# A change to a kernel

A Trainium2 kernel in Tile for eight cores. Each change is traced through the code before it is run; then its result is given, and at the end why.

## The inputs

From the reference program:

~~~python
D_MODEL = 1024
BATCH = 1
SEQ = 256
DEPTH = 2
N_A_LAYERS = DEPTH // 2
N_B_LAYERS = DEPTH - N_A_LAYERS
N_DENSE = (DEPTH + 1) // 2
N_MOE = DEPTH // 2
HEAD_DIM = 64
N_HEADS = D_MODEL // HEAD_DIM
LORA_DECAY = 64
LORA_ICLR = 64
LORA_VRES = 32
LORA_GATE = 160
GN_EPS = 64e-5
LN_EPS = 1e-5
MOBA_BLOCK = 256
MOBA_TOPK = 3
QUERY_CHUNK = 64
D_FF = 2816
N_EXPERTS = 8
TOP_K_EXPERTS = 2
D_FF_EXPERT = 3584
DEEPNORM_ALPHA = (2.0 * DEPTH) ** 0.25
DEEPNORM_BETA = (8.0 * DEPTH) ** -0.25
kernel_name = 'rwkv7_moba_yoco_deepnorm_moe'
~~~

The reference program's inputs, by name, type and shape, before any split over the cores:

~~~text
x: bfloat16 [1, 256, 1024]
rwkv_mu: bfloat16 [1, 6, 1024]
rwkv_w_rkv: bfloat16 [1, 3, 1024, 1024]
rwkv_w_out: bfloat16 [1, 1024, 1024]
rwkv_decay_w0: bfloat16 [1, 1024]
rwkv_decay_w1: bfloat16 [1, 1024, 64]
rwkv_decay_w2: bfloat16 [1, 64, 1024]
rwkv_iclr_a0: bfloat16 [1, 1024]
rwkv_iclr_a1: bfloat16 [1, 1024, 64]
rwkv_iclr_a2: bfloat16 [1, 64, 1024]
rwkv_vres_v0: bfloat16 [0, 1024]
rwkv_vres_v1: bfloat16 [0, 1024, 32]
rwkv_vres_v2: bfloat16 [0, 32, 1024]
rwkv_gate_g1: bfloat16 [1, 1024, 160]
rwkv_gate_g2: bfloat16 [1, 160, 1024]
rwkv_k_k: bfloat16 [1, 1024]
rwkv_k_a: bfloat16 [1, 1024]
rwkv_r_k: bfloat16 [1, 16, 64]
rwkv_gn_g: bfloat16 [1, 1024]
rwkv_gn_b: bfloat16 [1, 1024]
moba_w_k: bfloat16 [1024, 1024]
moba_w_v: bfloat16 [1024, 1024]
moba_w_q: bfloat16 [1, 1024, 1024]
moba_w_o: bfloat16 [1, 1024, 1024]
ffn_w_gate: bfloat16 [1, 1024, 2816]
ffn_w_up: bfloat16 [1, 1024, 2816]
ffn_w_down: bfloat16 [1, 2816, 1024]
moe_router: bfloat16 [1, 1024, 8]
moe_w_gate: bfloat16 [1, 8, 1024, 3584]
moe_w_up: bfloat16 [1, 8, 1024, 3584]
moe_w_down: bfloat16 [1, 8, 3584, 1024]
ln_g: bfloat16 [2, 2, 1024]
ln_b: bfloat16 [2, 2, 1024]
~~~

## The kernel

This version passes the check below. Parts that the changes do not touch are left out, as marked.

~~~python
import concourse.bass as bass
from concourse import mybir
BF = mybir.dt.bfloat16
F32 = mybir.dt.float32
A = mybir.AluOpType
AF = mybir.ActivationFunctionType
AX = mybir.AxisListType
GROUPS = [list(range(8))]
ALPHA = 4.0 ** 0.25
KAPPA = 0.6065306597126334 / 2.0
GN_EPS = 64e-5
# ... lines 12 to 18 stand in the diff
def input_shard_spec():
    return {
        "rwkv_w_rkv": (None, None, None, C8),
        "rwkv_w_out": (None, None, C8),
        "rwkv_decay_w0": (None, C8),
        "rwkv_decay_w2": (None, None, C8),
        "rwkv_iclr_a0": (None, C8),
        "rwkv_iclr_a2": (None, None, C8),
        "rwkv_gate_g2": (None, None, C8),
# ... lines 28 to 45 left out
def kernel(tc, ins, outs):
    try:
        _kernel(tc, ins, outs)
    except Done:
        pass
def _kernel(tc, ins, outs):
    nc = tc.nc
    V, S, G, T = nc.vector, nc.scalar, nc.gpsimd, nc.tensor
    out = outs[0]
    pid_sp = nc.sync.partition_id()
    pid_g = nc.gpsimd.partition_id()
    def dump(name, ap):
        if DBG == name:
            shp = ap.shape
            n = shp[-1]
# ... lines 61 to 152 stand in the diff
        wout = sb([128, 8, 128], BF, pool=mp)
        nc.sync.dma_start(out=wout[:], in_=ins["rwkv_w_out"][0].rearrange("(k p) f -> p k f", p=128))
        wfg = sb([128, 8, 352], BF, pool=mp)
# ... lines 156 to 161 stand in the diff
        wqkv = sb([128, 3, 8, 128], BF, pool=mp)
        for c, nm in enumerate(["moba_w_q", "moba_w_k", "moba_w_v"]):
            src = ins[nm][0] if nm == "moba_w_q" else ins[nm][:, :]
            nc.sync.dma_start(out=wqkv[:, c], in_=src.rearrange("(k p) f -> p k f", p=128))
        wo = sb([128, 8, 128], BF, pool=mp)
        nc.sync.dma_start(out=wo[:], in_=ins["moba_w_o"][0].rearrange("(k p) f -> p k f", p=128))
# ... lines 168 to 178 stand in the diff
        chunks = []
        pools = {}
        def load_chunk(i, pool=None):
            pool = pool or moe1
            tag, bufs = ("w1", N1) if pool is moe1 else ("w2", N2)
            uid[0] += 1
            if i < 28:
                w = pool.tile([128, 8, 256], BF, name=f"w{uid[0]}", tag=tag, bufs=bufs)
                c = (i // 2) * 256
                src = ins["moe_w_gate" if i % 2 == 0 else "moe_w_up"][0, 0, :, c:c + 256].rearrange("(k p) f -> p k f", p=128)
            else:
                w = pool.tile([128, 2, 1024], BF, name=f"w{uid[0]}", tag=tag, bufs=bufs)
                c = (i - 28) * 256
                src = ins["moe_w_down"][0, 0, c:c + 256, :].rearrange("(k p) f -> p k f", p=128)
            return w, nc.sync.dma_start(out=w[:], in_=src)
        def load_chunks(n, after=None):
            for _ in range(n):
                i = len(chunks)
                w, dma = load_chunk(i, moe2 if N1 <= i < N1 + N2 else None)
                chunks.append(w)
# ... lines 199 to 251 stand in the diff
        V.tensor_copy(hl[64:128, :], p1[64:128, :])
        pzw = psum([128, 256])
        T.matmul(pzw[:], lhsT=wa2[0:64, :], rhs=hl[0:64, :], start=True, stop=True)
        pza = psum([128, 256])
        T.matmul(pza[:], lhsT=wa2[64:128, :], rhs=hl[64:128, :], start=True, stop=True)
        thw = sb([128, 256])
# ... lines 258 to 276 stand in the diff
        cb = sb([128, 8])
        cmid = cs[:, 0:256].rearrange("p (c i) -> p c i", c=2)[:, :, 64]
        V.tensor_scalar(cb[:, 0:2], cmid, KAPPA, None, A.mult)
        V.tensor_scalar(cb[:, 2:4], cmid, -KAPPA, None, A.mult)
        V.tensor_tensor(cb[:, 4:5], cs[:, 64:65], cs[:, 192:193], A.subtract)
        ea = sb([128, 2, 132])
        en = sb([128, 2, 128])
        for c in range(2):
            S.activation(ea[:, c, 0:129], cs[:, 128 * c:128 * c + 129], AF.Exp, bias=cb[:, c:c + 1], scale=-KAPPA)
# ... lines 286 to 459 stand in the diff
            dst = sb([128, 8, 256], BF, name=name)
            with tc.collective(replica_groups=GROUPS, shared_outs=[dst[:]], sems=1) as cc:
                (recv,) = cc.sems
                inc = cc.remote_dma_broadcast_einops(dst[:], src[:], remote_sem=recv, repeat="R P F -> S P R F")
                cc.wait_inc(recv, inc, acquire=[dst[:]])
            return dst
        def alltoall(src, name):
            dst = sb([128, 8, 256], BF, name=name)
            with tc.collective(replica_groups=GROUPS, shared_outs=[dst[:]], sems=1) as cc:
                (recv,) = cc.sems
                inc = cc.remote_dma_broadcast_einops(dst[:], src[:], remote_sem=recv, rearrange="R P S F -> S P R F")
                cc.wait_inc(recv, inc, acquire=[dst[:]])
            return dst
        def weight_rows(parts, idx):
            n = sum(w.shape[-1] for w in parts(0))
            pw = psum([2, n])
            o = 0
            for j, w0 in enumerate(parts(0)):
                m = w0.shape[-1]
                for k in range(8):
                    T.matmul(pw[:, o:o + m], lhsT=gbc[:, idx, k], rhs=parts(k)[j], start=(k == 0), stop=(k == 7))
                o += m
            rows = sb([2, n], BF)
            S.copy(rows[:], pw[:])
            return rows
        def norm_exchange(p, ho, hog, idx, own=True):
            zg = sb([128, 256], BF, name="zb")
            V.scalar_tensor_tensor(zg[:], p[:], col(119 + idx), hog[:], A.mult, A.add)
            z = sb([128, 256], name="z")
            V.scalar_tensor_tensor(z[:], ho[:], ALPHA, p[:], A.mult, A.add)
            zb = sb([128, 2, 256], BF, name="sqz")
            S.copy(zb[:, 0], z[:])
            S.activation(zb[:, 1], z[:], AF.Square)
            za = sb([128, 8, 256], BF, name="za")
            pst = psum([128, 4])
            for q in range(2):
                for t in range(2):
                    T.matmul(pst[:, 2 * q + t:2 * q + t + 1], lhsT=zb[:, q, t * 128:(t + 1) * 128], rhs=ones[:, 0:1], start=True, stop=True)
# ... lines 498 to 500 left out
            with tc.collective(replica_groups=GROUPS, shared_outs=[za[:], sta[:]], sems=2) as cc:
                r1, r2 = cc.sems
                i1 = cc.remote_dma_broadcast_einops(za[:], zg[:], remote_sem=r1, repeat="R P F -> S P R F")
                i2 = cc.remote_dma_broadcast_einops(sta[:], st[:], remote_sem=r2, repeat="R P F -> S P R F")
                cc.wait_inc(r1, i1, acquire=[za[:]])
                cc.wait_inc(r2, i2, acquire=[sta[:]])
            red = sb([128, 4])
            V.tensor_reduce(red[:], sta[:].rearrange("p s q -> p q s"), AX.X, A.add)
# ... lines 509 to 511 left out
            V.tensor_scalar(m2[:, 2:4], red[:, 2:4], 1.0 / 1024, LN_EPS, A.mult, A.add)
            V.tensor_tensor(m2[:, 0:2], cf[:, 0:2], cf[:, 0:2], A.mult)
            V.tensor_tensor(cf[:, 2:4], m2[:, 2:4], m2[:, 0:2], A.subtract)
            G.tensor_tensor(cf[:, 4:6], cf[:, 2:4], mhalf[:, 0:2], A.pow)
# ... lines 516 to 519 left out
            for t in range(2):
                T.matmul(p2[:, t * 128:(t + 1) * 128], lhsT=cb[:, t], rhs=ident[:], start=True, stop=True)
            rows = sb([2, 256], BF)
            V.tensor_copy(rows[:], p2[:])
            if not own:
                return za, rows, cf, cb, None, None
# ... lines 526 to 528 left out
            for t in range(2):
                T.matmul(pb[:, t * 128:(t + 1) * 128], lhsT=rsb[:, t:t + 1].broadcast_to([128, 128]), rhs=ident[:], start=True, stop=True)
            rb = sb([128, 256], BF, name="rb")
            S.copy(rb[:], pb[:])
            def finish():
                po_ = psum([128, 256])
                T.matmul(po_[:], lhsT=gbo[:, idx], rhs=rows[:], start=True, stop=True)
                t_ = sb([128, 256], name="fth")
                V.scalar_tensor_tensor(t_[:], z[:], col(119 + idx), po_[:], A.mult, A.add)
                hn = sb([128, 256], name="ho")
                G.tensor_tensor(hn[:], t_[:], rb[:], A.mult)
                hg = sb([128, 256], name="hog")
                G.tensor_scalar(hg[:], hn[:], ag[:, idx + 1:idx + 2], None, A.mult)
                return hn, hg
            return za, rows, cf, cb, rb, finish
        def own_proj(w, src):
            p = psum([128, 256])
            for k in range(8):
                T.matmul(p[:], lhsT=w[:, k], rhs=src[:, k], start=(k == 0), stop=(k == 7))
            return p
        def silu_mul(dst, g, u, shape):
            th = sb(shape, name="th")
            S.activation(th[:], g, AF.Tanh, scale=0.5)
            sg = sb(shape, name="sg")
            V.scalar_tensor_tensor(sg[:], th[:], 1.0, g, A.add, A.mult)
            V.scalar_tensor_tensor(dst, sg[:], 0.5, u, A.mult, A.mult)
        def zeroed(shape):
            p = psum([128, shape[1]])
            T.matmul(p[0:shape[0]], lhsT=zrow[0:1, 0:shape[0]], rhs=zrow[0:1, 0:shape[1]], start=True, stop=False)
            return p[:]
        ya = broadcast(yf, "ga")
        hog0 = sb([128, 256], name="hog")
        G.tensor_scalar(hog0[:], xo[:], ag[:, 0:1], None, A.mult)
# ... lines 562 to 566 left out
        z1, rows, cf, cb_, rb, finish = norm_exchange(p1_, xo, hog0, 0)
# ... lines 568 to 570 left out
        for f in range(3):
            for q, (w, w2) in enumerate(((wfg, w2g), (wfu, w2u))):
                fs = slice(f * 128, f * 128 + fw[f])
# ... lines 574 to 578 left out
        for f in range(3):
            m = fw[f]
            gs = sb([128, 256], BF, name="gs")
            V.tensor_tensor(gs[0:m], pf[f][0][0:m], rb[0:m], A.mult)
            th = sb([128, 256], BF, name="fsg")
            S.activation(th[0:m], gs[0:m], AF.Tanh, scale=0.5)
            us = sb([128, 256], BF, name="us")
            V.tensor_tensor(us[0:m], pf[f][1][0:m], rb[0:m], A.mult)
            V.scalar_tensor_tensor(us[0:m], gs[0:m], 0.5, us[0:m], A.mult, A.mult)
            V.scalar_tensor_tensor(act[0:m, f], th[0:m], 1.0, us[0:m], A.add, A.mult)
        h1o, h1g = finish()
        part = sb([128, 8, 256], BF, name="part")
        for d in range(8):
            pd = psum([128, 256])
            for f in range(3):
                m = fw[f]
                T.matmul(pd[:], lhsT=wfd[0:m, f, d * 128:(d + 1) * 128], rhs=act[0:m, f], start=(f == 0), stop=(f == 2))
            if d % 2 == 0:
                V.tensor_copy(part[:, d], pd[:])
            else:
                S.copy(part[:, d], pd[:])
        def reduce8(part):
            rcv = alltoall(part, "ga")
            p = psum([128, 256])
            for r in range(8):
                T.matmul(p[:], lhsT=ident[:], rhs=rcv[:, r], start=(r == 0), stop=(r == 7))
            return p
        z2, rows, cf, cb_, rb, finish = norm_exchange(reduce8(part), h1o, h1g, 1)
# ... lines 607 to 613 left out
        for t in range(2):
            ts = slice(t * 128, (t + 1) * 128)
# ... lines 616 to 619 left out
        V.scalar_tensor_tensor(qT[:], pq_[:], 0.125, rb[:], A.mult, A.mult)
        kT = sb([128, 256], BF)
        V.tensor_tensor(kT[:], pk_[:], rb[:], A.mult)
        Va = sb([128, 2, 128], BF)
        for t in range(2):
            S.activation(Va[:, t], pv_[t][:], AF.Copy, scale=cf[:, 4 + t:5 + t])
        po = psum([128, 256])
        HP = [slice(0, 64), slice(64, 128)]
        pSs, pes, pTs = [], [], []
        for hp in HP:
            pS = psum([128, 384])
            T.matmul(pS[:, 0:128], lhsT=qT[hp, 0:128], rhs=kT[hp, 0:128], start=True, stop=False)
            T.matmul(pS[:, 0:128], lhsT=ident[:], rhs=negm[:], start=False, stop=True)
            T.matmul(pS[:, 128:384], lhsT=qT[hp, 128:256], rhs=kT[hp, :], start=True, stop=False)
            T.matmul(pS[:, 256:384], lhsT=ident[:], rhs=negm[:], start=False, stop=True)
            pSs.append(pS)
        for pS in pSs:
            nm = sb([128, 2])
            V.tensor_reduce(nm[:, 0:1], pS[:, 0:128], AX.X, A.max, negate=True)
# ... lines 639 to 655 left out
        for hp, pT in zip(HP, pTs):
# ... lines 657 to 663 left out
        z3, rows, cf, cb_, rb, finish = norm_exchange(own_proj(wo, oa), h2o, h2g, 2)
        pl = [psum([128, 16]) for t in range(2)]
# ... lines 666 to 670 left out
        h3k = sb([128, 2, 1024], BF, name="h3k")
        for t in range(2):
            pt = psum([128, 8, 128], BF)
# ... lines 674 to 706 left out
        part2 = sb([128, 8, 256], BF, name="part")
        actm = sb([128, 28, CAP], BF)
        def moe_pass(off, get_gu, get_d, first):
            P = sb([128, 2, CAP], BF, name="P")
            PG = sb([128, 2, CAP], BF, name="PG")
# ... lines 712 to 716 left out
            rw = sb([2, CAP], BF, name="rw")
            V.tensor_copy(rw[:], prw[:])
            pxs = [psum([128, 4, CAP]) for _ in range(2)]
            xs = sb([128, 8, CAP], BF, name="xs")
            for hf in range(2):
                for d in range(4):
                    for t in range(2):
                        kk = hf * 4 + d
# ... lines 725 to 743 left out
            PGT = sb([128, 256], BF, name="PGT")
# ... lines 745 to 752 left out
            ys = sb([128, 8, CAP], BF, name="ys")
            V.tensor_copy(ys[:, 0:4], py_[0][:])
            S.copy(ys[:, 4:8], py_[1][:])
            pyt = psum([128, 8, 128], BF)
            for d in range(8):
                T.transpose(pyt[0:CAP, d], ys[:, d], ident[:])
            yt = sb([128, 8, 128], BF, name="yt")
            V.tensor_copy(yt[0:CAP, 0:4], pyt[0:CAP, 0:4])
            S.copy(yt[0:CAP, 4:8], pyt[0:CAP, 4:8])
            for d in range(4):
                pd = psum([128, 2, 256])
                for e in range(2):
                    T.matmul(pd[:, e], lhsT=yt[0:CAP, 2 * d + e], rhs=PGT[0:CAP], start=True, stop=True)
                dst = part2[:, 2 * d:2 * d + 2]
# ... lines 767 to 781 left out
        z4, rows, cf, cb_, rb, finish = norm_exchange(reduce8(part2), h3o, h3g, 3, own=False)
        ob4 = sb([128, 2, 1024], BF, name="h3k")
# ... lines 784 to 798 left out
~~~

## The check

Each version is built for the chip and then run in the instruction-level simulator with its race detector on. The run must end, and the outputs must be finite and agree with the reference within bounds. A version can fail by a data race, a semaphore race, a deadlock, NaN or inf, wrong values, a read of memory that it has not written, or a refusal by the build. The simulator fills memory that was never written with NaN and refuses most reads of bytes that still belong to an earlier tile. Tile gives a tile its slot at its first write; tiles of one tag take their slots in the order in which the code first writes them, while other ready work may be reordered; a deadlock over slots is found when the kernel is built.

## Change 1, to the kernel above

~~~diff
--- before.py
+++ after.py
@@ -12,7 +12,7 @@
 LN_EPS = 1e-5
 C8 = ("core_a", "core_b", "hbm")
 DBG = None
-BUFS = {"za": 1, "zc": 1, "hT": 1, "part": 1, "ga": 1, "P": 1, "PG": 1, "xs": 1, "PGT": 1, "ys": 1, "yt": 1, "th": 2, "sg": 2, "h3k": 1, "Pn": 2, "PTn": 2, "Xn": 2, "Q": 1, "TT": 1, "zb": 1, "sqz": 1, "rb": 1, "ho": 2, "z": 1, "fth": 1, "fsg": 2, "gs": 2, "us": 2, "hog": 2, "rw": 1}
+BUFS = {"za": 1, "zc": 1, "hT": 1, "part": 1, "ga": 1, "P": 1, "PG": 1, "xs": 1, "PGT": 1, "ys": 1, "yt": 1, "th": 2, "sg": 2, "h3k": 1, "PP": 4, "Xn": 4, "Q": 2, "TT": 2, "zb": 1, "sqz": 1, "rb": 1, "ho": 2, "z": 1, "fth": 1, "fsg": 2, "gs": 2, "us": 2, "hog": 2, "rw": 1}
 CAP = 96
 N1, N2 = 19, 10
 SYNC = mybir.DependencyInfo(mybir.DependencyClass.Sync, mybir.DependencyReason.DATA)
@@ -61,92 +61,37 @@
             nc.gpsimd.dma_start(out=out[0, 0:shp[0], 0:n], in_=ap)
             raise Done()
     from contextlib import ExitStack
-    with tc.sbuf_pool(name="main", bufs=1) as mp, tc.sbuf_pool(name="moe1", bufs=1) as moe1, tc.psum_pool(name="ps", bufs=8) as psp, ExitStack() as late:
+    with tc.sbuf_pool(name="main", bufs=1) as mp, tc.sbuf_pool(name="moe1", bufs=1) as moe1, ExitStack() as late:
         uid = [0]
         early = ExitStack()
         cur = [early.enter_context(tc.sbuf_pool(name="rwkv", bufs=1))]
+        psp = [early.enter_context(tc.psum_pool(name="pse", bufs=1))]
+        NPS = {"ps": 5, "bg": 3}
         def sb(shape, dtype=F32, pool=None, name=None):
             uid[0] += 1
             nm = f"{name or 't'}{uid[0]}"
             tag = name if name in BUFS else nm
             return (pool or cur[0]).tile(shape, dtype, name=nm, tag=tag, bufs=BUFS.get(name, 1))
-        def psum(shape, dtype=F32):
-            return psp.tile(shape, dtype, name="ps", tag="ps")
-        ident = sb([128, 128], BF, pool=mp)
-        G.memset(ident[:], 1.0)
-        G.affine_select(ident[:], ident[:], [[1, 128]], A.is_equal, 0.0, base=0, channel_multiplier=-1)
-        blk = sb([128, 128], BF, pool=mp)
-        V.memset(blk[:], 0.0)
-        V.memset(blk[0:64, 0:64], 1.0)
-        V.memset(blk[64:128, 64:128], 1.0)
-        cmat = sb([128, 128], BF)
-        V.scalar_tensor_tensor(cmat[:], blk[:], -1.0 / 64, ident[:], A.mult, A.add)
-        ones = sb([128, 128], BF, pool=mp)
-        V.memset(ones[:], 1.0)
-        mask_t = sb([128, 2, 256], BF)
-        G.memset(mask_t[:], 1.0)
-        for q in range(2):
-            G.affine_select(mask_t[:, q, 0:128], mask_t[:, q, 0:128], [[1, 128]], A.is_gt, 0.0, base=0, channel_multiplier=-1)
-            G.affine_select(mask_t[:, q, 128:256], mask_t[:, q, 128:256], [[1, 128]], A.is_ge, 0.0, base=0, channel_multiplier=-1)
-        m32 = sb([128, 128], BF)
-        V.memset(m32[:], 0.0)
-        m64 = sb([128, 128], BF)
-        V.memset(m64[:], 0.0)
-        m128 = sb([128, 128], BF)
-        V.memset(m128[:], 0.0)
-        for q in range(4):
-            V.memset(m32[32 * q:32 * q + 32, 32 * q:32 * q + 32], 1.0)
-        m32u = sb([128, 128], BF)
-        G.affine_select(m32u[:], m32[:], [[1, 128]], A.is_gt, 0.0, base=0, channel_multiplier=-1)
-        m32l = sb([128, 128], BF)
-        G.affine_select(m32l[:], m32[:], [[-1, 128]], A.is_gt, 0.0, base=0, channel_multiplier=1)
-        V.memset(m64[32:64, 0:32], 1.0)
-        V.memset(m64[96:128, 64:96], 1.0)
-        V.memset(m128[64:128, 0:64], 1.0)
-        tri = sb([128, 128], BF, pool=mp)
-        V.tensor_copy(tri[:], mask_t[:, 0, 0:128])
-        iota_i = sb([128, 3 * CAP], mybir.dt.int32)
-        G.iota(iota_i[:], pattern=[[1, 3 * CAP]], base=0, channel_multiplier=0)
-        iota = sb([128, 3 * CAP], F32, pool=mp)
-        G.tensor_copy(iota[:], iota_i[:])
-        zrow = sb([1, 512], BF, pool=mp)
-        V.memset(zrow[:], 0.0)
-        mhalf = sb([128, 4], F32, pool=mp)
-        V.memset(mhalf[:], -0.5)
-        zero1 = sb([128, 1], F32, pool=mp)
-        V.memset(zero1[:], 0.0)
-        epsg = sb([128, 1], F32, pool=mp)
-        V.memset(epsg[:], GN_EPS)
-        epsl = sb([128, 1], F32, pool=mp)
-        V.memset(epsl[:], LN_EPS)
-        onesf = sb([128, 256], F32)
-        V.memset(onesf[:], 1.0)
-        negm = sb([128, 128], BF, pool=mp)
-        G.memset(negm[:], 0.0)
-        G.affine_select(negm[:], negm[:], [[-1, 128]], A.is_ge, -1e30, base=0, channel_multiplier=1)
-        vec = sb([128, 128], BF)
-        V.memset(vec[96:128, :], 0.0)
+        def psum(shape, dtype=F32, tag="ps"):
+            return psp[0].tile(shape, dtype, name="ps", tag=tag, bufs=NPS[tag])
         xin = sb([128, 2, 1024], BF)
-        nc.sync.dma_start(out=xin[:, 0, :], in_=ins["x"][0, 0:128, :])
-        nc.scalar.dma_start(out=xin[:, 1, :], in_=ins["x"][0, 128:256, :])
-        nc.scalar.dma_start(out=vec[0:48, :], in_=ins["rwkv_mu"][0].rearrange("c (k p) -> (c k) p", p=128))
-        nc.scalar.dma_start(out=vec[48:80, :], in_=ins["ln_g"].rearrange("l s (k p) -> (l s k) p", p=128))
-        nc.scalar.dma_start(out=vec[80:112, :], in_=ins["ln_b"].rearrange("l s (k p) -> (l s k) p", p=128))
+        for t in range(2):
+            nc.sync.dma_start(out=xin[:, t, :], in_=ins["x"][0, t * 128:(t + 1) * 128, :])
+        vecA = sb([56, 128], BF)
+        nc.scalar.dma_start(out=vecA[0:48, :], in_=ins["rwkv_mu"][0].rearrange("c (k p) -> (c k) p", p=128))
         for i, nm in enumerate(["rwkv_decay_w0", "rwkv_iclr_a0", "rwkv_k_k", "rwkv_k_a", "rwkv_r_k", "rwkv_gn_g", "rwkv_gn_b"]):
             src = ins[nm][:, :] if nm != "rwkv_r_k" else ins[nm].rearrange("a h n -> a (h n)")
-            nc.gpsimd.dma_start(out=vec[112 + i:113 + i, :], in_=src)
-        nc.sync.dma_start(out=vec[119:123, :], in_=ins["ln_g"][:, :, bass.ds(pid_sp * 128, 128)].rearrange("l s p -> (l s) p"))
-        nc.sync.dma_start(out=vec[123:127, :], in_=ins["ln_b"][:, :, bass.ds(pid_sp * 128, 128)].rearrange("l s p -> (l s) p"))
+            nc.scalar.dma_start(out=vecA[48 + i:49 + i, :], in_=src)
         wl = sb([128, 8, 288], BF)
         nc.sync.dma_start(out=wl[:, :, 0:64], in_=ins["rwkv_decay_w1"][0].rearrange("(k p) f -> p k f", p=128))
         nc.sync.dma_start(out=wl[:, :, 64:128], in_=ins["rwkv_iclr_a1"][0].rearrange("(k p) f -> p k f", p=128))
-        nc.sync.dma_start(out=wl[:, :, 128:288], in_=ins["rwkv_gate_g1"][0].rearrange("(k p) f -> p k f", p=128))
         wrkv = sb([128, 3, 8, 128], BF)
-        for c in range(3):
-            nc.sync.dma_start(out=wrkv[:, c], in_=ins["rwkv_w_rkv"][0, c].rearrange("(k p) f -> p k f", p=128))
         wa2 = sb([128, 128], BF)
         nc.sync.dma_start(out=wa2[0:64, :], in_=ins["rwkv_decay_w2"][0])
         nc.sync.dma_start(out=wa2[64:128, :], in_=ins["rwkv_iclr_a2"][0])
+        for c in (1, 0, 2):
+            nc.sync.dma_start(out=wrkv[:, c], in_=ins["rwkv_w_rkv"][0, c].rearrange("(k p) f -> p k f", p=128))
+        nc.sync.dma_start(out=wl[:, :, 128:288], in_=ins["rwkv_gate_g1"][0].rearrange("(k p) f -> p k f", p=128))
         g2 = sb([128, 2, 128], BF)
         nc.sync.dma_start(out=g2[:, 0, :], in_=ins["rwkv_gate_g2"][0, 0:128, :])
         nc.sync.dma_start(out=g2[0:32, 1, :], in_=ins["rwkv_gate_g2"][0, 128:160, :])
@@ -156,6 +101,14 @@
         nc.sync.dma_start(out=wfg[:], in_=ins["ffn_w_gate"][0].rearrange("(k p) f -> p k f", p=128))
         wfu = sb([128, 8, 352], BF, pool=mp)
         nc.sync.dma_start(out=wfu[:], in_=ins["ffn_w_up"][0].rearrange("(k p) f -> p k f", p=128))
+        vecB = sb([72, 128], BF)
+        nc.sync.dma_start(out=vecB[0:32, :], in_=ins["ln_g"].rearrange("l s (k p) -> (l s k) p", p=128))
+        nc.sync.dma_start(out=vecB[32:64, :], in_=ins["ln_b"].rearrange("l s (k p) -> (l s k) p", p=128))
+        nc.sync.dma_start(out=vecB[64:68, :], in_=ins["ln_g"][:, :, bass.ds(pid_sp * 128, 128)].rearrange("l s p -> (l s) p"))
+        nc.sync.dma_start(out=vecB[68:72, :], in_=ins["ln_b"][:, :, bass.ds(pid_sp * 128, 128)].rearrange("l s p -> (l s) p"))
+        gbo = sb([2, 4, 128], BF, pool=mp)
+        nc.sync.dma_start(out=gbo[0:1], in_=ins["ln_g"][:, :, bass.ds(pid_sp * 128, 128)].rearrange("l s p -> (l s) p").unsqueeze(0))
+        nc.sync.dma_start(out=gbo[1:2], in_=ins["ln_b"][:, :, bass.ds(pid_sp * 128, 128)].rearrange("l s p -> (l s) p").unsqueeze(0))
         wfd = sb([128, 3, 1024], BF, pool=mp)
         nc.sync.dma_start(out=wfd[:, 0:2, :], in_=ins["ffn_w_down"][0, 0:256, :].rearrange("(k p) f -> p k f", p=128))
         nc.sync.dma_start(out=wfd[0:96, 2, :], in_=ins["ffn_w_down"][0, 256:352, :])
@@ -168,11 +121,8 @@
         gb3 = sb([2, 1024], BF, pool=mp)
         gb4 = sb([2, 1024], BF, pool=mp)
         for tl, sl in ((gb3, 0), (gb4, 1)):
-            nc.scalar.dma_start(out=tl[0:1, :], in_=ins["ln_g"][1, sl:sl + 1, :])
-            nc.scalar.dma_start(out=tl[1:2, :], in_=ins["ln_b"][1, sl:sl + 1, :])
-        gbo = sb([2, 4, 128], BF, pool=mp)
-        nc.sync.dma_start(out=gbo[0:1], in_=ins["ln_g"][:, :, bass.ds(pid_sp * 128, 128)].rearrange("l s p -> (l s) p").unsqueeze(0))
-        nc.sync.dma_start(out=gbo[1:2], in_=ins["ln_b"][:, :, bass.ds(pid_sp * 128, 128)].rearrange("l s p -> (l s) p").unsqueeze(0))
+            nc.sync.dma_start(out=tl[0:1, :], in_=ins["ln_g"][1, sl:sl + 1, :])
+            nc.sync.dma_start(out=tl[1:2, :], in_=ins["ln_b"][1, sl:sl + 1, :])
         rtr = sb([128, 8, 9], BF, pool=mp)
         nc.sync.dma_start(out=rtr[:, :, 0:8], in_=ins["moe_router"][0].rearrange("(k p) f -> p k f", p=128))
         nc.sync.dma_start(out=rtr[:, :, 8:9], in_=ins["moe_router"][0, :, bass.ds(pid_sp, 1)].rearrange("(k p) f -> p k f", p=128))
@@ -199,53 +149,95 @@
                 if after is not None:
                     tc.add_manual_dep(dma.ins, after.ins.name, SYNC, reason="pace")
         load_chunks(N1)
+        ident = sb([128, 128], BF, pool=mp)
+        V.memset(ident[:], 1.0)
+        G.affine_select(ident[:], ident[:], [[1, 128]], A.is_equal, 0.0, base=0, channel_multiplier=-1)
+        ones = sb([128, 128], BF, pool=mp)
+        V.memset(ones[:], 1.0)
+        zrow = sb([1, 512], BF, pool=mp)
+        V.memset(zrow[:], 0.0)
+        mhalf = sb([128, 4], F32, pool=mp)
+        V.memset(mhalf[:], -0.5)
         xT = sb([128, 8, 258], BF)
         V.memset(xT[:, :, 0:2], 0.0)
-        for half in range(2):
-            pt = psum([128, 4, 256], BF)
-            for k in range(4):
+        identf = sb([128, 128], F32)
+        V.tensor_copy(identf[:], ident[:])
+        mask_t = sb([128, 256], BF)
+        V.memset(mask_t[:], 1.0)
+        G.affine_select(mask_t[:, 0:128], mask_t[:, 0:128], [[1, 128]], A.is_gt, 0.0, base=0, channel_multiplier=-1)
+        G.affine_select(mask_t[:, 128:256], mask_t[:, 128:256], [[1, 128]], A.is_ge, 0.0, base=0, channel_multiplier=-1)
+        m32 = sb([128, 128], BF)
+        V.memset(m32[:], 0.0)
+        for q in range(4):
+            V.memset(m32[32 * q:32 * q + 32, 32 * q:32 * q + 32], 1.0)
+        m32u = sb([128, 128], BF)
+        G.affine_select(m32u[:], m32[:], [[1, 128]], A.is_gt, 0.0, base=0, channel_multiplier=-1)
+        m32l = sb([128, 128], BF)
+        G.affine_select(m32l[:], m32[:], [[-1, 128]], A.is_gt, 0.0, base=0, channel_multiplier=1)
+        blk = sb([128, 128], BF)
+        V.memset(blk[:], 0.0)
+        V.memset(blk[0:64, 0:64], 1.0)
+        V.memset(blk[64:128, 64:128], 1.0)
+        onesf = sb([128, 256], F32)
+        V.memset(onesf[:], 1.0)
+        M1 = [sb([128, 2, 128], BF) for h in range(2)]
+        M2 = [sb([128, 2, 128], BF) for h in range(2)]
+        for h in range(2):
+            V.memset(M1[h][:], 0.0)
+            V.memset(M2[h][:], 0.0)
+        tri = sb([128, 128], BF, pool=mp)
+        G.tensor_copy(tri[:], mask_t[:, 0:128])
+        negm = sb([128, 128], BF, pool=mp)
+        V.memset(negm[:], 0.0)
+        G.affine_select(negm[:], negm[:], [[-1, 128]], A.is_ge, -1e30, base=0, channel_multiplier=1)
+        iota_i = sb([128, 3 * CAP], mybir.dt.int32)
+        G.iota(iota_i[:], pattern=[[1, 3 * CAP]], base=0, channel_multiplier=0)
+        iota = sb([128, 3 * CAP], F32, pool=mp)
+        G.tensor_copy(iota[:], iota_i[:])
+        xx = sb([128, 8, 256], BF)
+        for qd in range(4):
+            pt = psum([128, 2, 256], BF)
+            for k in range(2):
                 for t in range(2):
-                    kk = half * 4 + k
+                    kk = qd * 2 + k
                     T.transpose(pt[:, k, t * 128:(t + 1) * 128], xin[:, t, kk * 128:(kk + 1) * 128], ident[:])
-            if half == 0:
-                V.tensor_copy(xT[:, 0:4, 2:258], pt[:])
+            ks = slice(2 * qd, 2 * qd + 2)
+            if qd % 2 == 0:
+                V.tensor_copy(xT[:, ks, 2:258], pt[:])
             else:
-                S.copy(xT[:, 4:8, 2:258], pt[:])
-        pv = psum([128, 128], BF)
-        T.transpose(pv[:], vec[:], ident[:])
+                S.copy(xT[:, ks, 2:258], pt[:])
+            V.tensor_tensor(xx[:, ks], xT[:, ks, 1:257], xT[:, ks, 2:258], A.subtract)
         vt = sb([128, 128], F32, pool=mp)
-        V.tensor_copy(vt[:], pv[:])
+        pva = psum([128, 56], BF)
+        T.transpose(pva[:, 0:55], vecA[0:55, :], ident[0:55, 0:55])
+        mub = sb([128, 6, 8], BF)
+        V.tensor_copy(mub[:], pva[:, 0:48].rearrange("p (c k) -> p c k", c=6))
+        V.tensor_copy(vt[:, 112:119], pva[:, 48:55])
         vh = sb([128, 8], F32)
         V.tensor_scalar(vh[:, 0:4], vt[:, 112:116], 0.5, None, A.mult)
         V.tensor_scalar(vh[:, 4:5], vt[:, 115:116], -0.5, 1.0, A.mult, A.add)
         def col(i):
             return vt[:, i:i + 1]
-        gbc = sb([128, 3, 8, 2], BF, pool=mp)
-        for j in range(2):
-            V.tensor_copy(gbc[:, :, :, j], vt[:, 48 + 32 * j:72 + 32 * j].rearrange("p (i k) -> p i k", i=3))
-        ag = sb([128, 4], pool=mp)
-        V.tensor_scalar(ag[:], vt[:, 119:123], ALPHA, None, A.mult)
-        xo = sb([128, 256], BF, pool=mp)
-        G.tensor_copy(xo[:], xT[:, bass.ds(pid_g, 1), 2:258])
-        xx = sb([128, 8, 256], BF)
-        V.tensor_tensor(xx[:, 0:4], xT[:, 0:4, 1:257], xT[:, 0:4, 2:258], A.subtract)
-        V.tensor_tensor(xx[:, 4:8], xT[:, 4:8, 1:257], xT[:, 4:8, 2:258], A.subtract)
+        def scaled(dst, src, c, eng):
+            eng.tensor_tensor(dst, src, mub[:, c, :].unsqueeze(2).broadcast_to([128, 8, src.shape[-1]]), A.mult)
         wlm = sb([128, 8, 288], BF)
-        mub = sb([128, 3, 8], BF)
-        V.tensor_copy(mub[:], vt[:, 24:48].rearrange("p (c k) -> p c k", c=3))
-        for c, (lo, hi) in enumerate([(0, 64), (64, 128), (128, 288)]):
-            G.tensor_tensor(wlm[:, :, lo:hi], wl[:, :, lo:hi], mub[:, c, :].unsqueeze(2).broadcast_to([128, 8, hi - lo]), A.mult)
-        xm = sb([128, 3, 8, 256], BF)
-        for c in range(3):
+        wrm = sb([128, 3, 8, 128], BF)
+        scaled(wlm[:, :, 0:64], wl[:, :, 0:64], 3, V)
+        scaled(wlm[:, :, 64:128], wl[:, :, 64:128], 4, V)
+        for c in (1, 0, 2):
+            scaled(wrm[:, c], wrkv[:, c], c, V)
+        scaled(wlm[:, :, 128:288], wl[:, :, 128:288], 5, G)
+        def mixed(wa, wb, m, tag="ps"):
+            p = psum([128, 256], tag=tag)
             for k in range(8):
-                V.scalar_tensor_tensor(xm[:, c, k], xx[:, k], col(c * 8 + k), xT[:, k, 2:258], A.mult, A.add)
-        def lora(lo, m):
-            p = psum([128, 256])
+                T.matmul(p[0:m, :], lhsT=wa(k), rhs=xT[:, k, 2:258], start=(k == 0), stop=False)
             for k in range(8):
-                T.matmul(p[0:m, :], lhsT=wl[:, k, lo:lo + m], rhs=xT[:, k, 2:258], start=(k == 0), stop=False)
-            for k in range(8):
-                T.matmul(p[0:m, :], lhsT=wlm[:, k, lo:lo + m], rhs=xx[:, k], start=False, stop=(k == 7))
+                T.matmul(p[0:m, :], lhsT=wb(k), rhs=xx[:, k], start=False, stop=(k == 7))
             return p
+        def lora(lo, m, tag="ps"):
+            return mixed(lambda k: wl[:, k, lo:lo + m], lambda k: wlm[:, k, lo:lo + m], m, tag)
+        def proj(c, tag="ps"):
+            return mixed(lambda k: wrkv[:, c, k], lambda k: wrm[:, c, k], 128, tag)
         p1 = lora(0, 128)
         hl = sb([128, 256], BF)
         S.activation(hl[0:64, :], p1[0:64, :], AF.Tanh)
@@ -258,19 +250,16 @@
         S.activation(thw[:], pzw[:], AF.Tanh, bias=vh[:, 0:1], scale=0.5)
         tha = sb([128, 256])
         S.activation(tha[:], pza[:], AF.Tanh, bias=vh[:, 1:2], scale=0.5)
-        pg0 = lora(128, 128)
-        pg1 = lora(256, 32)
-        hg = sb([128, 2, 256], BF)
-        S.activation(hg[:, 0], pg0[:], AF.Tanh, scale=0.5)
-        S.activation(hg[0:32, 1], pg1[0:32], AF.Tanh, scale=0.5)
-        hg2 = sb([128, 2, 256], BF)
-        V.tensor_scalar(hg2[:, 0], hg[:, 0], 0.5, 0.5, A.mult, A.add)
-        V.tensor_scalar(hg2[0:32, 1], hg[0:32, 1], 0.5, 0.5, A.mult, A.add)
-        pg = psum([128, 256])
-        T.matmul(pg[:], lhsT=g2[:, 0], rhs=hg2[:, 0], start=True, stop=False)
-        T.matmul(pg[:], lhsT=g2[0:32, 1], rhs=hg2[0:32, 1], start=False, stop=True)
-        gT = sb([128, 256])
-        S.copy(gT[:], pg[:])
+        pk = proj(1)
+        sq = sb([128, 256], BF)
+        S.activation(sq[:], pk[:], AF.Square, scale=col(114))
+        pss = psum([128, 2, 2])
+        for t in range(2):
+            T.matmul(pss[:, t], lhsT=sq[:, t * 128:(t + 1) * 128], rhs=blk[:, 0:65:64], start=True, stop=True)
+        ss = sb([128, 4])
+        V.tensor_scalar(ss[:], pss[:].rearrange("p t h -> p (t h)"), 1e-24, None, A.max)
+        rnc = sb([128, 2, 2])
+        G.tensor_tensor(rnc[:].rearrange("p t h -> p (t h)"), ss[:], mhalf[:], A.pow)
         cs = sb([128, 260])
         V.memset(cs[:, 0:1], 0.0)
         V.tensor_tensor_scan(cs[:, 1:257], thw[:], onesf[:], 0.0, A.add, A.add)
@@ -286,174 +275,217 @@
             S.activation(en[:, c], cs[:, 128 * c + 1:128 * c + 129], AF.Exp, bias=cb[:, 2 + c:3 + c], scale=KAPPA)
         ff = sb([128, 1])
         S.activation(ff[:], cb[:, 4:5], AF.Exp, scale=KAPPA)
-        def proj(c):
-            p = psum([128, 256])
-            for k in range(8):
-                T.matmul(p[:], lhsT=wrkv[:, c, k], rhs=xm[:, c, k], start=(k == 0), stop=(k == 7))
-            return p
-        pr, pk, pvv = proj(0), proj(1), proj(2)
+        pr = proj(0)
         v3 = lambda ap: ap.rearrange("p (c i) -> p c i", c=2)
-        sq = sb([128, 256], BF)
-        S.activation(sq[:], pk[:], AF.Square, scale=col(114))
-        pss = psum([128, 256])
-        T.matmul(pss[:], lhsT=blk[:], rhs=sq[:], start=True, stop=True)
-        ss = sb([128, 256])
-        V.tensor_scalar(ss[:], pss[:], 1e-24, None, A.max)
-        lnk = sb([128, 256])
-        S.activation(lnk[:], ss[:], AF.Ln)
+        AR = sb([128, 2, 2, 128], BF)
+        BK = sb([128, 2, 2, 128], BF)
+        e1 = sb([128, 256])
+        V.scalar_tensor_tensor(v3(e1[:]), v3(tha[:]), 1.0, en[:], A.add, A.mult)
+        tk = sb([128, 256])
+        G.tensor_scalar(tk[:], tha[:], vh[:, 3:4], vh[:, 4:5], A.mult, A.add)
+        prn = psum([128, 256])
+        for t in range(2):
+            T.matmul(prn[:, t * 128:(t + 1) * 128], lhsT=rnc[:, t].unsqueeze(2).broadcast_to([128, 2, 64]), rhs=identf[:], start=True, stop=True)
         rn = sb([128, 256])
-        S.activation(rn[:], lnk[:], AF.Exp, scale=-0.5)
+        S.copy(rn[:], prn[:])
         kkn = sb([128, 256])
         V.scalar_tensor_tensor(kkn[:], pk[:], col(114), rn[:], A.mult, A.mult)
-        AR = sb([128, 2, 2, 128], BF)
         V.scalar_tensor_tensor(AR[:, :, 0], v3(kkn[:]), -1.0, ea[:, :, 0:128], A.mult, A.mult)
+        V.scalar_tensor_tensor(BK[:, 0], v3(kkn[:]), 0.5, v3(e1[:]), A.mult, A.mult)
         V.tensor_tensor(AR[:, :, 1], v3(pr[:]), ea[:, :, 1:129], A.mult)
-        aa = sb([128, 256])
-        V.tensor_scalar(aa[:], tha[:], 0.5, 0.5, A.mult, A.add)
-        bb = sb([128, 256])
-        V.tensor_tensor(bb[:], kkn[:], aa[:], A.mult)
-        BK = sb([128, 2, 2, 128], BF)
-        V.tensor_tensor(BK[:, 0], v3(bb[:]), en[:], A.mult)
-        tk = sb([128, 256])
-        V.tensor_scalar(tk[:], tha[:], vh[:, 3:4], vh[:, 4:5], A.mult, A.add)
         k2 = sb([128, 256])
         V.tensor_tensor(k2[:], pk[:], tk[:], A.mult)
-        V.tensor_tensor(BK[:, 1], v3(k2[:]), en[:], A.mult)
+        G.tensor_tensor(BK[:, 1], v3(k2[:]), en[:], A.mult)
         BKf = sb([128, 2, 128], BF)
-        V.tensor_scalar(BKf[:], BK[:, :, 0], ff[:], None, A.mult)
-        rkb = sb([128, 256], BF)
-        V.scalar_tensor_tensor(rkb[:], pr[:], col(116), k2[:], A.mult, A.mult)
+        G.tensor_scalar(BKf[:], BK[:, :, 0], ff[:], None, A.mult)
+        HS = [slice(0, 64), slice(64, 128)]
+        bc2 = lambda m: m.unsqueeze(1).broadcast_to([128, 2, 128])
+        def evac(h, dst, src):
+            if h == 0:
+                V.tensor_copy(dst, src)
+            else:
+                S.copy(dst, src)
+        PP, X = [], []
+        for h, hp in enumerate(HS):
+            pd = psum([128, 2, 2, 128])
+            for c in range(2):
+                T.matmul(pd[:, 0, c], lhsT=AR[hp, c, 0], rhs=BK[hp, 0, c], start=True, stop=True)
+            for c in range(2):
+                T.matmul(pd[:, 1, c], lhsT=BK[hp, 0, c], rhs=AR[hp, c, 0], start=True, stop=True)
+            pp = sb([128, 2, 2, 128], BF, name="PP")
+            V.tensor_tensor(pp[:, 0], pd[:, 0], bc2(m32l[:]), A.mult)
+            V.tensor_tensor(pp[:, 1], pd[:, 1], bc2(m32u[:]), A.mult)
+            S.copy(M1[h][32:64, :, 0:32], pd[32:64, 0, :, 0:32])
+            S.copy(M1[h][96:128, :, 64:96], pd[96:128, 0, :, 64:96])
+            S.copy(M2[h][64:128, :, 0:64], pd[64:128, 0, :, 0:64])
+            x0 = sb([128, 2, 128], BF, name="Xn")
+            G.tensor_tensor(x0[:], pp[:, 1], bc2(ident[:]), A.add)
+            PP.append(pp)
+            X.append(x0)
+        for lev in range(4):
+            for h in range(2):
+                kinds = 2 if lev < 3 else 1
+                pq = psum([128, 2, 2, 128])
+                for kd in range(kinds):
+                    for m in range(2):
+                        T.matmul(pq[:, kd, m], lhsT=PP[h][:, 1 - kd, m], rhs=PP[h][:, kd, m], start=True, stop=True)
+                pn = sb([128, 2, 2, 128], BF, name="PP")
+                evac(h, pn[:, 0:kinds], pq[:, 0:kinds])
+                PP[h] = pn
+            for h in range(2):
+                px = psum([128, 2, 128])
+                for m in range(2):
+                    if h == 1:
+                        T.matmul(px[:, m], lhsT=ident[:], rhs=X[h][:, m], start=True, stop=False)
+                    T.matmul(px[:, m], lhsT=PP[h][:, 0, m], rhs=X[h][:, m], start=(h == 0), stop=True)
+                xn = sb([128, 2, 128], BF, name="Xn")
+                if h == 0:
+                    V.tensor_tensor(xn[:], px[:], X[h][:], A.add)
+                else:
+                    S.copy(xn[:], px[:])
+                X[h] = xn
+        for M in (M1, M2):
+            Qs, TTs = [], []
+            for h in range(2):
+                pq = psum([128, 2, 128])
+                for m in range(2):
+                    T.matmul(pq[:, m], lhsT=M[h][:, m], rhs=X[h][:, m], start=True, stop=True)
+                Q = sb([128, 2, 128], BF, name="Q")
+                evac(h, Q[:], pq[:])
+                ptt = psum([128, 2, 128], BF)
+                for m in range(2):
+                    T.transpose(ptt[:, m], X[h][:, m], ident[:])
+                TT = sb([128, 2, 128], BF, name="TT")
+                evac(h, TT[:], ptt[:])
+                Qs.append(Q)
+                TTs.append(TT)
+            for h in range(2):
+                px = psum([128, 2, 128])
+                for m in range(2):
+                    if h == 1:
+                        T.matmul(px[:, m], lhsT=ident[:], rhs=X[h][:, m], start=True, stop=False)
+                    T.matmul(px[:, m], lhsT=TTs[h][:, m], rhs=Qs[h][:, m], start=(h == 0), stop=True)
+                xn = sb([128, 2, 128], BF, name="Xn")
+                if h == 0:
+                    V.tensor_tensor(xn[:], px[:], X[h][:], A.add)
+                else:
+                    S.copy(xn[:], px[:])
+                X[h] = xn
+        pvv = proj(2, "bg")
         vT = sb([128, 256], BF)
         S.copy(vT[:], pvv[:])
-        ptv = psum([128, 2, 128], BF)
+        ptv = psum([128, 2, 128], BF, tag="bg")
         for t in range(2):
             T.transpose(ptv[:, t], vT[:, t * 128:(t + 1) * 128], ident[:])
         Vt = sb([128, 2, 128], BF)
         S.copy(Vt[:], ptv[:])
-        psb = psum([128, 256])
-        T.matmul(psb[:], lhsT=blk[:], rhs=rkb[:], start=True, stop=True)
-        bon = sb([128, 256])
-        V.tensor_tensor(bon[:], psb[:], vT[:], A.mult)
-        V.tensor_scalar(bon[:], bon[:], col(118), None, A.add)
-        D = sb([128, 4, 128], BF)
-        M1 = sb([128, 4, 128], BF)
-        M2 = sb([128, 4, 128], BF)
-        DT = sb([128, 4, 128], BF)
-        bc4 = lambda m, n: m[:].unsqueeze(1).broadcast_to([128, n, 128])
         AbT = sb([128, 2, 3, 256], BF)
         AkT = sb([128, 2, 3, 256], BF)
-        for h in range(2):
-            hp = slice(64 * h, 64 * h + 64)
-            pl = psum([128, 2, 128])
+        raw = sb([128, 2, 2, 256], BF)
+        rawb = sb([128, 2, 2, 128], BF)
+        for h, hp in enumerate(HS):
             for c in range(2):
-                T.matmul(pl[:, c], lhsT=AR[hp, c, 0], rhs=BK[hp, 0, c], start=True, stop=True)
-            V.tensor_tensor(D[:, 2 * h:2 * h + 2], pl[:], bc4(m32l, 2), A.mult)
-            V.tensor_tensor(M1[:, 2 * h:2 * h + 2], pl[:], bc4(m64, 2), A.mult)
-            V.tensor_tensor(M2[:, 2 * h:2 * h + 2], pl[:], bc4(m128, 2), A.mult)
-            for c in range(2):
-                pa = psum([128, 2, 256])
-                arf = AR[hp, c].rearrange("p q i -> p (q i)")
-                T.matmul(pa[:, 0], lhsT=BK[hp, 0, c], rhs=arf, start=True, stop=True)
-                T.matmul(pa[:, 1], lhsT=BK[hp, 1, c], rhs=arf, start=True, stop=True)
-                V.tensor_tensor(DT[:, 2 * h + c], pa[:, 0, 0:128], m32u[:], A.mult)
-                V.tensor_tensor(AbT[:, h, c], pa[:, 0], mask_t[:, 0], A.mult)
-                V.tensor_tensor(AkT[:, h, c], pa[:, 1], mask_t[:, 0], A.mult)
-            pa = psum([128, 2, 256])
+                pa = psum([128, 256], tag="bg")
+                T.matmul(pa[:], lhsT=BK[hp, 1, c], rhs=AR[hp, c].rearrange("p q i -> p (q i)"), start=True, stop=True)
+                S.copy(raw[:, h, c], pa[:])
+                G.tensor_tensor(AkT[:, h, c], raw[:, h, c], mask_t[:], A.mult)
             arf = AR[hp, 1].rearrange("p q i -> p (q i)")
+            pa = psum([128, 2, 256], tag="bg")
             T.matmul(pa[:, 0], lhsT=BKf[hp, 0], rhs=arf, start=True, stop=True)
             T.matmul(pa[:, 1], lhsT=BKf[hp, 1], rhs=arf, start=True, stop=True)
             S.copy(AbT[:, h, 2], pa[:, 0])
             S.copy(AkT[:, h, 2], pa[:, 1])
-        P, PT = D, DT
-        X = sb([128, 4, 128], BF)
-        V.tensor_tensor(X[:], DT[:], bc4(ident, 4), A.add)
-        for lev in range(4):
-            pp = psum([128, 4, 128])
-            for m in range(4):
-                T.matmul(pp[:, m], lhsT=PT[:, m], rhs=P[:, m], start=True, stop=True)
-            Pn = sb([128, 4, 128], BF, name="Pn")
-            V.tensor_copy(Pn[:], pp[:])
-            if lev < 3:
-                pq = psum([128, 4, 128])
-                for m in range(4):
-                    T.matmul(pq[:, m], lhsT=P[:, m], rhs=PT[:, m], start=True, stop=True)
-                PTn = sb([128, 4, 128], BF, name="PTn")
-                S.copy(PTn[:], pq[:])
-                PT = PTn
-            P = Pn
-            px = psum([128, 4, 128])
-            for m in range(4):
-                T.matmul(px[:, m], lhsT=ident[:], rhs=X[:, m], start=True, stop=False)
-                T.matmul(px[:, m], lhsT=P[:, m], rhs=X[:, m], start=False, stop=True)
-            Xn = sb([128, 4, 128], BF, name="Xn")
-            S.copy(Xn[:], px[:])
-            X = Xn
-        for M in (M1, M2):
-            pq = psum([128, 4, 128])
-            for m in range(4):
-                T.matmul(pq[:, m], lhsT=M[:, m], rhs=X[:, m], start=True, stop=True)
-            Q = sb([128, 4, 128], BF, name="Q")
-            V.tensor_copy(Q[:], pq[:])
-            ptt = psum([128, 4, 128], BF)
-            for m in range(4):
-                T.transpose(ptt[:, m], X[:, m], ident[:])
-            TT = sb([128, 4, 128], BF, name="TT")
-            S.copy(TT[:], ptt[:])
-            px = psum([128, 4, 128])
-            for m in range(4):
-                T.matmul(px[:, m], lhsT=ident[:], rhs=X[:, m], start=True, stop=False)
-                T.matmul(px[:, m], lhsT=TT[:, m], rhs=Q[:, m], start=False, stop=True)
-            Xn = sb([128, 4, 128], BF, name="Xn")
-            S.copy(Xn[:, 0:2], px[:, 0:2])
-            V.tensor_copy(Xn[:, 2:4], px[:, 2:4])
-            X = Xn
+            pa = psum([128, 2, 128], tag="bg")
+            for c in range(2):
+                T.matmul(pa[:, c], lhsT=BK[hp, 0, c], rhs=AR[hp, c, 1], start=True, stop=True)
+            S.copy(rawb[:, h], pa[:])
+            G.tensor_tensor(AbT[:, h, 0:2, 128:256], rawb[:, h], bc2(mask_t[:, 128:256]), A.mult)
+        R0 = sb([128, 128], BF)
+        R1 = sb([128, 128])
+        for c, R in enumerate((R0, R1)):
+            pa = psum([128, 128], tag="bg")
+            for h, hv in enumerate(HS):
+                if c == 0:
+                    T.matmul(pa[:, hv], lhsT=AkT[:, h, 0, 0:128], rhs=Vt[:, 0, hv], start=True, stop=True)
+                else:
+                    T.matmul(pa[:, hv], lhsT=AkT[:, h, 1, 0:128], rhs=Vt[:, 1, hv], start=True, stop=False)
+                    T.matmul(pa[:, hv], lhsT=AkT[:, h, 2, 0:128], rhs=Vt[:, 0, hv], start=False, stop=True)
+            S.copy(R[:], pa[:])
+        pg0 = lora(128, 128, "bg")
+        pg1 = lora(256, 32, "bg")
+        hg = sb([128, 2, 256], BF)
+        S.activation(hg[:, 0], pg0[:], AF.Tanh, scale=0.5)
+        S.activation(hg[0:32, 1], pg1[0:32], AF.Tanh, scale=0.5)
+        hg2 = sb([128, 2, 256], BF)
+        G.tensor_scalar(hg2[:, 0], hg[:, 0], 0.5, 0.5, A.mult, A.add)
+        G.tensor_scalar(hg2[0:32, 1], hg[0:32, 1], 0.5, 0.5, A.mult, A.add)
+        pg = psum([128, 256], tag="bg")
+        T.matmul(pg[:], lhsT=g2[:, 0], rhs=hg2[:, 0], start=True, stop=False)
+        T.matmul(pg[:], lhsT=g2[0:32, 1], rhs=hg2[0:32, 1], start=False, stop=True)
+        gT = sb([128, 256])
+        S.copy(gT[:], pg[:])
+        rkb = sb([128, 256], BF)
+        V.scalar_tensor_tensor(rkb[:], pr[:], col(116), k2[:], A.mult, A.mult)
+        psb = psum([128, 256], tag="bg")
+        T.matmul(psb[:], lhsT=blk[:], rhs=rkb[:], start=True, stop=True)
+        bon = sb([128, 256])
+        V.tensor_tensor(bon[:], psb[:], vT[:], A.mult)
+        G.tensor_scalar(bon[:], bon[:], col(118), None, A.add)
+        xo = sb([128, 256], BF, pool=mp)
+        G.tensor_copy(xo[:], xT[:, bass.ds(pid_g, 1), 2:258])
         U = sb([128, 2, 128], BF)
+        yf = sb([128, 256], BF, pool=mp)
+        Rr = R0
         for c in range(2):
-            pr_ = psum([128, 128])
-            for h in range(2):
-                hv = slice(64 * h, 64 * h + 64)
+            if c == 1:
+                pa = psum([128, 128])
+                for h, hv in enumerate(HS):
+                    T.matmul(pa[:, hv], lhsT=AbT[:, h, 2, 0:128], rhs=U[:, 0, hv], start=True, stop=True)
+                Rr = sb([128, 128], BF)
+                V.tensor_tensor(Rr[:], pa[:], R1[:], A.add)
+            pu = psum([128, 128])
+            for h, hv in enumerate(HS):
+                T.matmul(pu[:, hv], lhsT=X[h][:, c], rhs=Rr[:, hv], start=True, stop=True)
+            V.tensor_copy(U[:, c], pu[:])
+            py = psum([128, 128])
+            for h, hv in enumerate(HS):
                 if c == 0:
-                    T.matmul(pr_[:, hv], lhsT=AkT[:, h, 0, 0:128], rhs=Vt[:, 0, hv], start=True, stop=True)
+                    seq = [(AkT, 0, Vt, 0), (AbT, 0, U, 0)]
                 else:
-                    T.matmul(pr_[:, hv], lhsT=AkT[:, h, 1, 0:128], rhs=Vt[:, 1, hv], start=True, stop=False)
-                    T.matmul(pr_[:, hv], lhsT=AkT[:, h, 2, 0:128], rhs=Vt[:, 0, hv], start=False, stop=False)
-                    T.matmul(pr_[:, hv], lhsT=AbT[:, h, 2, 0:128], rhs=U[:, 0, hv], start=False, stop=True)
-            Rr = sb([128, 128], BF)
-            V.tensor_copy(Rr[:], pr_[:])
-            pu = psum([128, 128])
-            for h in range(2):
-                hv = slice(64 * h, 64 * h + 64)
-                T.matmul(pu[:, hv], lhsT=X[:, 2 * h + c], rhs=Rr[:, hv], start=True, stop=True)
-            V.tensor_copy(U[:, c], pu[:])
-        py = psum([128, 256])
-        for h in range(2):
-            hv = slice(64 * h, 64 * h + 64)
-            T.matmul(py[hv, 0:128], lhsT=Vt[:, 0, hv], rhs=AkT[:, h, 0, 128:256], start=True, stop=False)
-            T.matmul(py[hv, 0:128], lhsT=U[:, 0, hv], rhs=AbT[:, h, 0, 128:256], start=False, stop=True)
-            T.matmul(py[hv, 128:256], lhsT=Vt[:, 0, hv], rhs=AkT[:, h, 2, 128:256], start=True, stop=False)
-            T.matmul(py[hv, 128:256], lhsT=U[:, 0, hv], rhs=AbT[:, h, 2, 128:256], start=False, stop=False)
-            T.matmul(py[hv, 128:256], lhsT=Vt[:, 1, hv], rhs=AkT[:, h, 1, 128:256], start=False, stop=False)
-            T.matmul(py[hv, 128:256], lhsT=U[:, 1, hv], rhs=AbT[:, h, 1, 128:256], start=False, stop=True)
-        ysb = sb([128, 256], BF)
-        S.copy(ysb[:], py[:])
-        dump("yraw", ysb[:])
-        pyc = psum([128, 256])
-        T.matmul(pyc[:], lhsT=cmat[:], rhs=ysb[:], start=True, stop=True)
-        ysq = sb([128, 256], BF)
-        S.activation(ysq[:], pyc[:], AF.Square)
-        pvar = psum([128, 256])
-        T.matmul(pvar[:], lhsT=blk[:], rhs=ysq[:], start=True, stop=True)
-        lv = sb([128, 256])
-        S.activation(lv[:], pvar[:], AF.Ln, bias=epsg[:], scale=1.0 / 64)
-        rs = sb([128, 256])
-        S.activation(rs[:], lv[:], AF.Exp, scale=-0.5)
-        yn = sb([128, 256])
-        V.tensor_tensor(yn[:], pyc[:], rs[:], A.mult)
-        V.scalar_tensor_tensor(yn[:], yn[:], col(117), bon[:], A.mult, A.add)
-        yf = sb([128, 256], BF, pool=mp)
-        V.tensor_tensor(yf[:], yn[:], gT[:], A.mult)
+                    seq = [(AkT, 2, Vt, 0), (AkT, 1, Vt, 1), (AbT, 2, U, 0), (AbT, 1, U, 1)]
+                for i, (a_, pr_i, b_, ch) in enumerate(seq):
+                    T.matmul(py[:, hv], lhsT=a_[:, h, pr_i, 128:256], rhs=b_[:, ch, hv], start=(i == 0), stop=(i == len(seq) - 1))
+            bs = sb([128, 2, 6])
+            mv = sb([128, 2, 2])
+            for h, hv in enumerate(HS):
+                V.bn_stats(bs[:, h], py[:, hv])
+                V.bn_aggr(mv[:, h], bs[:, h])
+            ve = sb([128, 2])
+            V.tensor_scalar(ve[:], mv[:, :, 1], GN_EPS, None, A.add)
+            rg = sb([128, 2])
+            G.tensor_tensor(rg[:], ve[:], mhalf[:, 0:2], A.pow)
+            yn = sb([128, 128], BF)
+            for h, hv in enumerate(HS):
+                V.tensor_scalar(yn[:, hv], py[:, hv], mv[:, h, 0:1], rg[:, h:h + 1], A.subtract, A.mult)
+            pyt = psum([128, 128], BF)
+            T.transpose(pyt[:], yn[:], ident[:])
+            cs_ = slice(c * 128, (c + 1) * 128)
+            t_ = sb([128, 128])
+            V.scalar_tensor_tensor(t_[:], pyt[:], col(117), bon[:, cs_], A.mult, A.add)
+            V.tensor_tensor(yf[:, cs_], t_[:], gT[:, cs_], A.mult)
         dump("yf", yf[:])
+        pvb = psum([128, 72], BF, tag="bg")
+        T.transpose(pvb[:], vecB[:], ident[0:72, 0:72])
+        S.copy(vt[:, 48:112], pvb[:, 0:64])
+        S.copy(vt[:, 119:127], pvb[:, 64:72])
+        gbc = sb([128, 3, 8, 2], BF, pool=mp)
+        for j in range(2):
+            G.tensor_copy(gbc[:, :, :, j], vt[:, 48 + 32 * j:72 + 32 * j].rearrange("p (i k) -> p i k", i=3))
+        ag = sb([128, 4], pool=mp)
+        G.tensor_scalar(ag[:], vt[:, 119:123], ALPHA, None, A.mult)
         early.close()
+        psp[0] = late.enter_context(tc.psum_pool(name="psl", bufs=8, reuse_waits="tile"))
+        NPS["ps"] = 8
         moe2 = late.enter_context(tc.sbuf_pool(name="moe2", bufs=1, reuse_waits="tile"))
         cur[0] = late.enter_context(tc.sbuf_pool(name="late", bufs=1, reuse_waits="tile"))
         def broadcast(src, name):
~~~

### Trace

1. Hunks in order.
 - `BUFS`: `Pn`/`PTn` leave, `PP` 4, `Xn` 4, `Q` 2, `TT` 2.
 - PSUM: one pool of 8 becomes `pse` with tags `ps` 5 and `bg` 3, closed with `early`; then `psl` with 8.
 - Constants move after the loads; `cmat`, `m64`, `m128`, `zero1`, `epsg`, `epsl` leave; `identf` enters.
 - `vec` splits into `vecA` [56,128] and `vecB` [72,128]; `gbo` and the `gb3`/`gb4` loads move on the sync queue.
 - `xm` is replaced by scaled weights `wrm`; `xT` is built in four quarters.
 - The key norm uses `pss` [128,2,2], pow and an fp32 matmul.
 - The inverse chain becomes per head; M1/M2 are filled by copies.
 - `bg` work: `vT`, AkT, AbT, R0/R1, gate, bonus.
 - Output is token-major with bn_stats, then transposed.

2. Who writes the vectors? `vecA` rows 0:48 hold mu, rows 48..54 seven vectors; row 55 is never written. The transpose reads `vecA[0:55, :]`, so row 55 is not read. The output has 55 bf16 elements, an odd count. The Trainium skill's PSUM page says an odd count zeroes the half-word after the last element; here that is element 55 of the 56-wide `pva`, which nobody reads. `vt[:, 112:119]` gets `pva[:, 48:55]`, so col(114) is k_k, 116 r_k, 117 gn_g, 118 gn_b, as before. `vecB` rows 0:72 are all written; rows 0:64 go to vt 48:112 and 64:72 to 119:127. `vt[:, 0:48]` stays unwritten, but its old readers, `col(c * 8 + k)` and the old `mub`, are gone.

3. Does the mixing keep its value? `mub` is [128,6,8]. r, k and v use entries 0..2 on `wrkv`; the loras use 3, 4, 5. `mixed` sums W·xT and (mu·W)·xx in one 16-matmul group: start only at k=0 of the first loop, stop at k=7 of the second. That equals W·(x + mu·xx). `xx[:, ks]` reads columns 1:257 and 2:258; columns 0:2 are memset. Quarters 0..3 cover k = 0..7. Values agree.

4. Key norm. `blk[:, 0:65:64]` takes columns 0 and 64, so `pss[:, t]` holds token-by-head sums. `ss` and `rnc` are SBUF, legal for GPSIMD. `prn` with lhsT `rnc[:, t]` expanded to [128,2,64] and rhs `identf` gives out[m,n] = rnc[n, head(m)], the per-channel norm. Both operands are fp32, and the output is 256 fp32, half a bank. Then BK0 = kkn·0.5·(tha+1)·en equals the old kkn·aa·en. AR0, AR1, BK1 and BKf keep their formulas; the GPSIMD operands `tha`, `k2`, `en`, `BK`, `ff` are all SBUF.

5. Inverse chain. `pd` is [128,2,2,128] fp32, 2 KiB, exactly one bank. `pd[:, 0]` is the old `pl`, `pd[:, 1]` the old DT source. Within one `pd` every matmul uses the same row half `hp`, so no two row tiles meet in one bank. The M1 copies take rows 32:64 × columns 0:32 and 96:128 × 64:96, the old m64; M2 takes 64:128 × 0:64, the old m128; the rest is the earlier memset zero. Start partitions are 32, 64 and 96.
 Level 0: kd=0 multiplies PPᵀ by P, kd=1 the reverse, as before. Level 3 has kinds=1, leaving `pn[:, 1]` unwritten; only `PP[h][:, 0]` is read there, and nothing follows.
 For h=0, `px` omits the identity matmul and the vector add supplies X; for h=1 the identity group runs start, then stop, before the next m opens.

6. Could slots lock? PP: pp0, pp1, then level 0's pair take four slots. Level 1's pair takes pp0 and pp1, whose readers are level 0's matmuls, and `x0`. Level 3's pair takes level 1's. Xn: x0, x1, level 0's pair, then level 1 reuses x0, x1, already read in level 0. Six rounds follow the same pattern; the final X pair is not overwritten since no Xn follows. Q and TT 2: M2's tiles reuse M1's after M1's `px`.

7. PSUM tags. In `ps`, `pk` is held until `k2`, and `pr` until `rkb`, which the code writes after the chain. Even with both held, three slots remain for `pq`, `ptt`, `px`, each released by its own evacuation; nothing in the chain needs more than that at once. `rkb` needs only `pr`, `k2` and `col(116)`, so `pr` is not in a cycle. In `bg`, `pg0`, `pg1` and `pg` need three: pg0 and pg1 are released by the Tanh reads, which do not need `pg`. `psb` waits on `rkb`, with no further `ps` tile needed. No cycle.

8. AbT is only partly written: [:, h, 0:2, 128:256] and all of [:, h, 2]. Readers are `AbT[:, h, 2, 0:128]` and `AbT[:, h, pr_i, 128:256]` with 0, 1, 2. All are written.

9. Recurrence. R0 = Ak0·V0; R1 = Ak1·V1 + Ak2·V0 in fp32; for c=1, Rr adds Ab2·U0. These are the old terms. `py` for c=1 runs four terms per head, start at i=0 and stop at 3; head 1's start clears bits of head 0's finished group only, while data stays, as the skill's PSUM page describes. Statistics are mean and variance over 64 columns, then (py−mean)·rg, transposed, ·gn_g + bon, ·gT. Pointer scalars are both fp32. Formula matches the former GroupNorm.

10. Engine sharing of a bank: `pd` is read by vector and scalar; Tile orders same-bank pairs within a tensor. `psl` takes the banks of `pse` after `early.close()`, with `reuse_waits="tile"`, the form the passing SBUF pools use; tiles there wait on the earlier tiles' accessors. `pvb`'s copies are tracked likewise.

11. Space: xm frees 12288 bytes; wrm takes 6144, raw 2048, rawb 1024, identf 512. D, DT and the first X leave as well. No growth. The moved DMAs are plain copies on HWDGE queues; a dtype cast would be refused there, but rwkv_mu and ln_g were already loaded into bf16 that way.

12. Removed `zero1`, `epsl`, `epsg` have no printed later reader; lines left out cannot be judged.

13. Weighing: no fault follows from the printed lines. The riskiest new access is the partly written `AbT` and the level-3 `pn`, closed by the read indices in steps 5 and 8. The remaining doubt lies in builder rules for the broadcast fp32 stationary operand and the odd transpose. The forecast is a pass.

Verdict before the run: it passes the check (chance of passing: 77 in 100).

### Result

The version was refused by the build.

~~~text
AssertionError: matmul: the stationary operand (lhsT) lowers to [[4, 128], [1, 2], [0, 64]], which must be a [K, M] pattern with exactly one free dimension (got 3 dims including the partition dim); slice or rearrange lhsT so its free dims merge (the compiler back end: "RHS AP can only have one free dimension")
~~~

## Trying a fix

The stationary operand of the `prn` matmul is `rnc[:, t].unsqueeze(2).broadcast_to([128, 2, 64])`. `rnc` has 2·2 = 4 elements per partition, hence `[4, 128]`; the two heads give `[1, 2]`, and the repeat of each head gives `[0, 64]`. Steps 1 and 0 cannot merge, so there are three dims in all and two free ones, where lhsT may have one. The change introduced this line; steps 4 and 13 of the trace checked its value and doubted the broadcast, but passed it. This repair supplies the same 128 stationary columns under one free step. Writing the repeats into an fp32 SBUF tile makes them contiguous, and keeps the full 128-row output without splitting the fp32 matmul into column halves. The other printed stationary operands are single slices or single broadcasts.

~~~diff
--- before.py
+++ after.py
@@ -284,7 +284,9 @@
         tk = sb([128, 256])
         G.tensor_scalar(tk[:], tha[:], vh[:, 3:4], vh[:, 4:5], A.mult, A.add)
+        rnx = sb([128, 2, 2, 64])
+        V.tensor_copy(rnx[:], rnc[:].unsqueeze(3).broadcast_to([128, 2, 2, 64]))
         prn = psum([128, 256])
         for t in range(2):
-            T.matmul(prn[:, t * 128:(t + 1) * 128], lhsT=rnc[:, t].unsqueeze(2).broadcast_to([128, 2, 64]), rhs=identf[:], start=True, stop=True)
+            T.matmul(prn[:, t * 128:(t + 1) * 128], lhsT=rnx[:, t].rearrange("p h n -> p (h n)"), rhs=identf[:], start=True, stop=True)
         rn = sb([128, 256])
         S.copy(rn[:], prn[:])
~~~

`rnx[:, t]` is 2·64 contiguous fp32 values, so its free dims merge into one of 128, and the product is unchanged. The tile costs 1024 bytes per partition, less than what `xm` freed net of `wrm`, `raw`, `rawb` and `identf`. It adds no PSUM tile. The remaining risk is a later refusal hidden by this one, such as the odd transpose of 55 columns, or a slot cycle among the five `ps` tiles. Chance of passing: 74 in 100.

The patched version passed the check.

The run confirms that the build accepts the merged operand and that neither the odd transpose nor a slot cycle was hidden behind the refusal; it was not run on a chip. The patch cures the fault for the check. It gives up no part of the change, but adds one vector copy and a 1024-byte tile between `rnc` and `prn`. One matmul per head, with a single-step broadcast and its own 64 output rows, is another form the code suggests.

## Why change 1 failed

The rule that decides the case comes from the message: a stationary operand must be a [K, M] pattern with exactly one free dimension. A broadcast passes only when its dimensions merge into one step. Before the change the key norm used `lhsT=blk[:]`, a plain 128-column slice, and formed the reciprocal norm per channel afterwards with Ln and Exp, so no broadcast operand was needed there.

On a chip. The build refuses this version, so no program exists and nothing reaches a chip.

The trace in hindsight. Step 4 went wrong. It quoted the operand, "`rnc[:, t]` expanded to [128,2,64]", and tested values, dtype and bank size, but took for granted that a stationary operand may have two free dimensions. Writing out its steps would have shown that they do not merge. The printed stationary operands point the same way: `rsb[:, t:t + 1].broadcast_to([128, 128])` and `gbc[:, idx, k]` each have one free dimension. Step 4 also called the result a norm; `mhalf` is -0.5, so `rnc` holds the reciprocal norm, which has no part in the refusal. Step 13 named the "broadcast fp32 stationary operand" as a doubt, yet did not work it out and forecast a pass.

Step 7 said that `pg0`, `pg1` and `pg` need three `bg` buffers; the Tanh reads come before `pg`'s matmuls and can free the first two, so its conclusion stands. The other doubt of step 13, the odd transpose, came to nothing: that line is unchanged in the patched version, which passed.

To carry over. When a change feeds a broadcast or sliced view to a matmul as `lhsT`, write its [step, count] pairs and check that the free dimensions merge into one; a middle dimension with step 1 over an inner step of 0 does not.
